# A change to a kernel

A Trainium2 kernel in raw Bass. Each change is traced through the code before it is run; then its result is given, and at the end why.

## The inputs

From the reference program:

~~~python
D_MODEL = 1024
BATCH = 1
SEQ = 1024
DEPTH = 1
DEC_BATCH = 8
DEC_SEQ = 1
PAST_LEN = 1024
PAGE_SIZE = 128
DIL_GROUPS = ((128, 1), (512, 4), (2048, 16))
N_GROUPS = len(DIL_GROUPS)
HEADS_PER_GROUP = 4
ATT_HEADS = N_GROUPS * HEADS_PER_GROUP
ATT_HEAD_DIM = 64
ATT_WIDTH = ATT_HEADS * ATT_HEAD_DIM
ATT_OUT_WIDTH = HEADS_PER_GROUP * ATT_HEAD_DIM
ALIBI_EXP = 8.0
DN_HEADS = 4
DN_HEAD_DIM = 128
DN_WIDTH = DN_HEADS * DN_HEAD_DIM
DN_CONV = 4
DN_CHUNK = 64
DT_MIN = 1e-3
DT_MAX = 1e-1
D_FF = 2816
FFN_CONV = 3
DEEPNORM_ALPHA = (2 * DEPTH) ** 0.25
DEEPNORM_BETA = (8 * DEPTH) ** -0.25
LN_EPS = 1e-5
RMS_EPS = 1e-6
OFF_DN_QKV = 3 * ATT_WIDTH
OFF_DN_Z = OFF_DN_QKV + 3 * DN_WIDTH
OFF_DN_BETA = OFF_DN_Z + DN_WIDTH
OFF_DN_A = OFF_DN_BETA + DN_HEADS
OFF_GATE = OFF_DN_A + DN_HEADS
IN_WIDTH = OFF_GATE + 2 * D_MODEL
kernel_name = 'hybrid_dilated_attn_gated_deltanet_convffn_deepnorm_step'
~~~

The reference program's inputs, by name, type and shape:

~~~text
x_prompt: float32 [1, 1024, 1024]
x_sample: float32 [8, 1, 1024]
cache_kv_w128: float32 [1, 8, 128, 2, 4, 64]
cache_kv_w512: float32 [1, 8, 512, 2, 4, 64]
cache_kv_w2048: float32 [1, 8, 1024, 2, 4, 64]
state_dn_conv: float32 [1, 8, 3, 1536]
state_dn_S: float32 [1, 8, 4, 128, 128]
state_ffn_conv: float32 [1, 8, 2, 2816]
w_in: float32 [1, 1024, 6408]
w_dn_conv: float32 [1, 4, 1536]
dn_a_log: float32 [1, 4]
dn_dt_bias: float32 [1, 4]
dn_onorm_w: float32 [1, 128]
w_att_out: float32 [1, 256, 1024]
w_dn_out: float32 [1, 512, 1024]
w_o: float32 [1, 1024, 1024]
ln1_g: float32 [1, 1024]
ln1_b: float32 [1, 1024]
w_up: float32 [1, 1024, 5632]
w_ffn_conv: float32 [1, 3, 2816]
b_ffn_conv: float32 [1, 2816]
w_down: float32 [1, 2816, 1024]
ln2_g: float32 [1, 1024]
ln2_b: float32 [1, 1024]
~~~

## The kernel

This version passes the check below. Parts that the changes do not touch are left out, as marked.

~~~python
import numpy as np
import concourse.bass as bass
from concourse import mybir
from contextlib import ExitStack
F32 = mybir.dt.float32
F32R = mybir.dt.float32r
ALU = mybir.AluOpType
ACT = mybir.ActivationFunctionType
AX = mybir.AxisListType
P = 128
D_MODEL, SEQ, SAMPLES = 1024, 1024, 8
D_FF = 2816
# ... lines 13 to 15 left out
DN_H, DN_D = 4, 128
TOK = SEQ + SAMPLES
THIRDS = 3
TW = TOK // THIRDS
# ... lines 20 to 51 left out
SPOTS, SPOT = 4, TW // 4
PAIRS = KT // 2
# ... lines 54 to 61 left out
def third(j):
    return slice(j * TW, (j + 1) * TW)
def build(nc, I, O):
    ctx = ExitStack()
    with ctx:
        def sem(name):
            return ctx.enter_context(nc.semaphore(name))
        def held(stack, name, shape, dt=F32):
            return stack.enter_context(nc.sbuf_tensor(name, shape, dt))
# ... lines 71 to 80 left out
        ident = cst[:, C_ID:C_ID + P]
# ... lines 82 to 160 left out
        late = ExitStack()
        with late:
            hh = held(late, "hh", [P, THIRDS, KT, TW], F32R)
            hl = held(late, "hl", [P, THIRDS, KT, TW], F32R)
            acc = held(late, "acc", [P, KT, TOK])
            ab = held(late, "ab", [P, 2 + TOK])
            cc = held(late, "cc", [P, TOK])
            gl = held(late, "gl", [P, TOK])
# ... lines 169 to 175 stand in the diff
            dwh = held(part, "dwh", [P, KT - 1, PIECES[-1] * P], F32R)
            dwl = held(part, "dwl", [P, KT - 1, PIECES[-1] * P], F32R)
            dws = held(part, "dws", [P, KT - 3, PIECES[-1] * P])
        U = ctx.enter_context(nc.psum_tensor("U", [P, 3, 512], F32))
        B34 = ctx.enter_context(nc.psum_tensor("B34", [P, 2, 512], F32))
        B56 = ctx.enter_context(nc.psum_tensor("B56", [P, 2, 512], F32))
# ... lines 182 to 203 left out
        sample_rows = sem("sample_rows")
        samp_in, samp_pe, samp_act, samp_dve = sem("samp_in"), sem("samp_pe"), sem("samp_act"), sem("samp_dve")
        dcst_in, dn_in, z_in, att_in = sem("dcst_in"), sem("dn_in"), sem("z_in"), sem("att_in")
# ... lines 207 to 215 stand in the diff
        last_in = [sem(f"last_in{n}") for n in range(3)]
        ds_in, ds_pe, ds_act, ds_dve, ds_scaled, ds_prod, ds_new, ds_o = (
            sem(n) for n in ("ds_in", "ds_pe", "ds_act", "ds_dve", "ds_scaled", "ds_prod", "ds_new", "ds_o"))
# ... lines 219 to 256 left out
        class Steps:
            def __init__(self, eng, s):
                self.eng, self.s, self.base, self.n = eng, s, 0, 0
            def item(self, index, per):
                self.base, self.n, self.per = index * per, 0, per
            def link(self, ins):
                self.n += 1
                ins.then_inc(self.s, 1)
                self.eng.wait_ge(self.s, self.base + self.n)
# ... lines 266 to 321 left out
        def tiles():
            u = U_GATE + EARLY
            for i, n in enumerate(BESIDE_TILE):
# ... lines 325 to 340 left out
            return tuple(h[:, f // 2 - 1].rearrange("p k t -> p (k t)")[:, c] for h in (hh, hl))
        def last_slices():
            for j in range(THIRDS):
# ... lines 344 to 349 stand in the diff
            for n in LAST_SUMS.get(s, (s - 1,)):
                SUMMED[n] = s
        def two(q):
            return slice(2 * q, 2 * q + 2)
        def ffn_tiles(eng, f0, n):
            if f0 == 0:
                yield from peeled(0, 2)
                yield from pairs(eng, 2, n - 2)
            else:
# ... lines 359 to 364 stand in the diff
            for n in PIECES:
                yield n, f0, u0, before
                f0, u0, before = f0 + n, u0 + 2 * n + KT, before + 3 * KT
        block = ctx.enter_context(nc.Block())
        @block.sync
        def _(sp):
# ... lines 371 to 453 left out
            def decays(t):
                sp.dma_start(ET[:].rearrange("p h q -> p (h q)"), g_scr[t:t + 1, :].to_broadcast([P, DN_H * P])).then_inc(
# ... lines 456 to 509 left out
            def x_of(f, n):
                sp.dma_start(acc[:, bass.ds(f, n), :], I["xT"][:, bass.ds(f, n), :]).then_inc(acc_in, 16)
# ... lines 512 to 542 left out
            for j in range(THIRDS):
                for q in range(PAIRS):
                    sp.wait_ge(ln_aff, (THIRDS + j) * PAIRS + q + 1)
                    sp.dma_start(O["y"][:, two(q), third(j)], acc[:, two(q), third(j)]).then_inc(y_stored, 16)
            sp.wait_ge(y_stored, 16 * THIRDS * PAIRS)
# ... lines 548 to 550 left out
        def _(pool):
            def low(u, par):
                pool.wait_ge(w_hi, u + 1)
                nc.gpsimd.tensor_tensor(wl[:, par, :], stage[:, par, :], wh[:, par, :].bitcast(F32),
                                        ALU.subtract).then_inc(w_lo, 1)
# ... lines 556 to 586 left out
            def root(ln, j):
                pool.wait_ge(ln_var, ln * THIRDS + j + 1)
                nc.gpsimd.tensor_tensor(lst[0:SPOT, j, 8:12], lst[0:SPOT, j, 4:8], mhalf[0:SPOT, 0:SPOTS], ALU.pow).then_inc(
                    ln_root, 1)
            def h_lows(j, q):
                pool.wait_ge(h_high, j * PAIRS + q + 1)
                nc.gpsimd.tensor_tensor(hl[:, j, two(q), :], acc[:, two(q), third(j)], hh[:, j, two(q), :].bitcast(F32),
                                        ALU.subtract).then_inc(h_low, 1)
# ... lines 595 to 597 left out
            for f in range(2, KT):
                a, b = mix_weights(f)
                pool.wait_ge(w_hi, U_MIX + f + 1)
                nc.gpsimd.tensor_tensor(b, stage[:, f % 2, :], a.bitcast(F32), ALU.subtract).then_inc(w_lo, 1)
            root(0, 0)
            root(0, 1)
# ... lines 604 to 611 left out
            root(0, 2)
# ... lines 613 to 615 left out
            for u, par, _ in pairs(pool, U_FFN + 3, U_LAST - U_FFN - 2):
                low(u, 1 - par)
            for u in range(U_LAST + 1, UNITS):
                n = u - U_LAST - 1
# ... lines 620 to 627 stand in the diff
                hi, lo = x or (xh, xl)
                for n, (k, xk) in enumerate(ks):
                    w = slice(k * P, (k + 1) * P)
                    for m, (a, b) in enumerate(((wh, hi), (wl, hi), (wh, lo))):
                        col = b[:, j, xk, :] if hi is hh else b[:, xk, third(j)]
# ... lines 633 to 644 left out
            ba_bank = (B34[0:16, 0, 0:TW], B34[0:16, 1, 0:TW], B56[0:16, 0, 0:TW])
            pe.wait_ge(wba_split, 2)
            for k in range(KT):
# ... lines 648 to 650 left out
                for j in range(THIRDS):
                    nc.tensor.matmul(ba_bank[j], wbr[:, k, :], xh[:, k, third(j)], start=first, stop=False)
                for j in range(THIRDS):
                    nc.tensor.matmul(U[:, j, 0:TW], wh[:, 0, w], xh[:, k, third(j)], start=first, stop=False)
                pe.wait_ge(w_lo, 1)
                for j in range(THIRDS):
                    nc.tensor.matmul(U[:, j, 0:TW], wl[:, 0, w], xh[:, k, third(j)], start=False, stop=False)
                pe.wait_ge(x_lo, k + 1)
                for j in range(THIRDS):
                    ins = nc.tensor.matmul(ba_bank[j], wbr[:, k, :], xl[:, k, third(j)], start=False, stop=last)
                if last:
                    ins.then_inc(ba_rows, 1)
                for j in range(THIRDS):
                    ins = nc.tensor.matmul(U[:, j, 0:TW], wh[:, 0, w], xl[:, k, third(j)], start=False, stop=last)
# ... lines 665 to 680 left out
            for b, par, g, n, prev, kind in blocks_of(pe):
# ... lines 682 to 697 left out
                for j in range(2):
                    ins = nc.tensor.transpose(B7[:, j * P:(j + 1) * P], v_st[:, j, :], ident)
# ... lines 700 to 704 left out
                for slot in range(HPG):
                    for part in range(parts):
                        c = ((slot % 2) * 2 + part) * P
                        ins = nc.tensor.transpose(B56[:, slot // 2, c:c + P], pb[:, slot, part, :], ident)
# ... lines 709 to 721 left out
            def quarter(u, par, j, c):
                if c == 0:
                    pe.wait_ge(taken, u * 3 + (j - 2))
                for m in range(4 * c, 4 * c + 4):
                    a, x = ((wh, xh), (wl, xh), (wh, xl))[m % 3]
                    k = m // 3
                    ins = nc.tensor.matmul(U[:, j, 0:TW], a[:, par, k * P:(k + 1) * P], x[:, k, third(j)],
# ... lines 729 to 825 left out
            for i, u, units in tiles():
# ... lines 827 to 867 left out
                for lv in range(LEVELS):
# ... lines 869 to 878 left out
                    elif lv == LEVELS - 2:
                        for h, n, r, c in quarter_blocks((0, 2)):
                            ins = nc.tensor.matmul(B56[QUARTER[n + 1], 1, c], Lo32[r, h, :], X[r, h, :], start=True,
                                                   stop=True)
                    else:
                        pe.wait_ge(xt_diag, i * 2 + 1)
                        for h in range(DN_H):
                            ins = nc.tensor.matmul(B56[HI, 1, h * HB:(h + 1) * HB], Loff[LO, h, :], Xw[LO, h, :],
# ... lines 887 to 892 left out
                    if lv == 5:
# ... lines 894 to 896 left out
                        for n in range(2):
                            ins = nc.tensor.transpose(B34[:, 0, n * P:(n + 1) * P], ao[:].rearrange(
                                "p h e -> p (h e)")[:, n * P:(n + 1) * P], ident)
# ... lines 900 to 906 left out
                    if lv < LEVELS - 2:
                        for h, n, r, c in quarter_blocks():
                            ins = nc.tensor.matmul(B56[r, 0, c], XTq[r, h, :], Y[r, h, :], start=True, stop=True)
# ... lines 910 to 912 left out
                    elif lv == LEVELS - 2:
                        for h, n, r, c in quarter_blocks((1,)):
                            ins = nc.tensor.matmul(B56[r, 0, c], XTq[r, h, :], Y[r, h, :], start=True, stop=True)
# ... lines 916 to 936 left out
            nc.tensor.matmul(B34[:, 1, 64:128], s64[0:64, 1, 0:1].to_broadcast([64, P]), ident[0:64, 0:64], start=True,
# ... lines 938 to 948 left out
            for n in range(8):
                h, b0 = n // 2, n % 2 * 4
                pe.wait_ge(ds_scaled, n + 1)
                bank = B56[:, n % 2, :]
                nc.tensor.matmul(bank, dcst[:, D_ONE:D_ONE + P], sdv[:, n % 2].rearrange("p i k -> p (i k)"),
                                 start=True, stop=False)
                for i in range(4):
                    col = h * SAMPLES + b0 + i
                    ins = nc.tensor.matmul(bank[:, i * P:(i + 1) * P], s64[:, 4, col:col + 1].to_broadcast([P, P]),
# ... lines 958 to 968 left out
            nc.tensor.matmul(B34[:, 1, 64:96], s64[0:32, 1, 1:2].to_broadcast([32, P]), ident[0:32, 0:32], start=True,
                             stop=True).then_inc(ds_pe, 1)
            beside.rest()
            dbank = (B34[:, 0, :], B34[:, 1, :], B56[:, 0, :])
# ... lines 973 to 981 left out
                    products(dbank[j][:, 0:TW], par, j, [(k, k) for k in range(2, 6)], (oh, ol)).then_inc(slice_done, 1)
            for f in range(2):
                branch(f, f, f == 0)
# ... lines 985 to 991 stand in the diff
                    for w in range(SPOTS):
                        a, c = j * TW + w * SPOT, 8 * j + n * SPOTS + w
# ... lines 994 to 1009 stand in the diff
                pe.wait_ge(w_lo, u + 1)
                products(U[:, j, 0:TW], par, j, ks, parts).then_inc(slice_done, 1)
            def last_later(u, n, before, last, count, read=None):
# ... lines 1013 to 1022 left out
            def mix_products(f, j, s, ks, first=True, last=True):
                a, b = mix_weights(f)
                for k in ks:
                    c = slice(k * P, (k + 1) * P)
                    for m, (w, x) in enumerate(((a, xh), (b, xh), (a, xl))):
                        ins = nc.tensor.matmul(U[:, s % 3, 0:TW], w[:, c], x[:, k, third(j)],
                                               start=first and k == ks[0] and m == 0, stop=last and k == ks[-1] and m == 2)
                return ins
            for f, j, s in mix_slices():
# ... lines 1032 to 1042 left out
                beside = {16: (ln_stats, 0), 17: (ln_stats, 1), 18: (ln_spread, 0), 19: (ln_spread, 1)}.get(s)
# ... lines 1044 to 1054 left out
            def first_tile():
                pe.wait_ge(w_lo, U_FFN + 1)
                for j in range(THIRDS):
# ... lines 1058 to 1061 left out
                    for q in range(PAIRS):
                        pe.wait_ge(h_low, j * PAIRS + q + 1)
                        ffn_slice(OPEN_A[j], 0, j, slice(2 * q, 2 * q + 2), q == 0, q == PAIRS - 1)
# ... lines 1065 to 1121 left out
        def _(act):
# ... lines 1123 to 1125 left out
            act.dma_start(bac[:], I["bac"].to_broadcast([P, 2, DN_H])).then_inc(consts_in, 16)
            def high(u, par):
                act.wait_ge(w_in[par], (u - par) * 8 + 16)
                after(act, slice_done, u * 3 - 3)
                nc.scalar.activation(wh[:, par, :], stage[:, par, :], ACT.Copy).then_inc(w_hi, 1)
            def take(u, j, dst):
                act.wait_ge(slice_done, u * 3 + (j + 1))
                nc.scalar.activation(dst, U[:, j, 0:TW], ACT.Copy).then_inc(taken, 1)
            act.wait_ge(wba_in, 16)
            nc.scalar.activation(wbr[:, :, 0:8], wba[:], ACT.Copy).then_inc(wba_split, 1)
            high(0, 0)
            for k in range(KT):
                act.wait_ge(x_in[k // 2], 16)
                nc.scalar.activation(xh[:, k, :], xraw[:, k, :], ACT.Copy).then_inc(x_hi, 1)
# ... lines 1140 to 1147 left out
            nc.scalar.activation(babuf[:, 2], babuf[:, 0], ACT.Tanh, scale=0.5).then_inc(ba_act, 1)
            nc.scalar.activation(babuf[:, 4], babuf[:, 3], ACT.Exp, scale=-1.0).then_inc(ba_act, 1)
# ... lines 1150 to 1153 left out
            for b, par, g, n, prev, kind in blocks_of(act):
# ... lines 1155 to 1167 left out
                nc.scalar.activation(vtok[:, par, :], B7[:, 0:256], ACT.Copy).then_inc(v_taken, 1)
# ... lines 1169 to 1184 left out
                nc.scalar.activation(dst, src, ACT.Copy).then_inc(pt_taken, 1)
# ... lines 1186 to 1189 left out
                if kind == "dn":
                    act.wait_ge(conv_step, f * CONV_STEPS + CONV_STEPS)
                    nc.scalar.activation(thb[:, 0:SEQ], cb[:, 0:SEQ], ACT.Tanh, scale=0.5).then_inc(conv_tanh, 1)
                elif kind == "z":
                    act.wait_ge(taken, u * 3 + 3)
                    nc.scalar.activation(thb[:], pre[:, par, 3:3 + TOK], ACT.Tanh, scale=0.5).then_inc(conv_tanh, 1)
                    if isinstance(b, int) and b == 2 * BLOCKS + 4:
                        act.wait_ge(conv_step, 12 * CONV_STEPS + SAMPLE_STEPS)
                        nc.scalar.activation(sacc[:, 1], sacc[:, 0], ACT.Tanh, scale=0.5).then_inc(sample_rows, 1)
            def start_unit(u, par):
                high(u + 1, 1 - par)
            def quarter(u, par, j, c):
                if c == 5:
# ... lines 1203 to 1205 left out
                    nc.scalar.activation(gth[:, par, third(j)], U[:, j, 0:TW], ACT.Tanh, scale=0.5).then_inc(taken, 1)
# ... lines 1207 to 1213 left out
            nc.scalar.activation(flat[:, 2048:2304], B7[0:SAMPLES, 0:256], ACT.Copy).then_inc(samp_act, 1)
            act.wait_ge(samp_act, 1)
            nc.scalar.activation(sq[:, :, 0, :], sq[:, :, 0, :], ACT.Copy, scale=HD ** -0.5).then_inc(samp_act, 1)
# ... lines 1217 to 1219 left out
            nc.scalar.activation(qb[:, 2, :], B34[:, 1, 0:256], ACT.Copy).then_inc(samp_act, 1)
# ... lines 1221 to 1230 left out
            nc.scalar.activation(oh[:, 0:2, SEQ:TOK], osp, ACT.Copy).then_inc(ao_high, 1)
# ... lines 1232 to 1237 left out
            nc.scalar.activation(onh[:], cst[:, C_ON:C_ON + 1], ACT.Copy, scale=0.5).then_inc(cf_act, 1)
            nc.scalar.activation(gT[:], B56[0:DN_H * TILES, 0, 0:P], ACT.Copy).then_inc(g_turned, 1)
# ... lines 1240 to 1246 left out
            def decayed_out(t):
                act.wait_ge(ks_done, t + 1)
                after(act, of_low, t)
                for h in range(DN_H):
                    ins = nc.scalar.activation(of[:, h, :], B34[:, 1, h * P:(h + 1) * P], ACT.Identity, bias=0.0,
                                               scale=cf[:, 1, t * DN_H + h:t * DN_H + h + 1])
                ins.then_inc(qs_taken, 1)
            def update_of(t):
                act.wait_ge(u_done, t + 1)
                nc.scalar.activation(us[:], B34[:, 0, :], ACT.Copy, scale=-1.0).then_inc(u_taken, 1)
# ... lines 1257 to 1259 left out
            def out_high(t):
                act.wait_ge(of_ready, t + 1)
                nc.scalar.activation(oh[:, 2:6, t * P:(t + 1) * P], of[:], ACT.Copy).then_inc(of_high, 1)
# ... lines 1263 to 1265 left out
            for i, u, units in tiles():
                beside = Beside(u, u % 2, units, quarter, start_unit)
                f_turn, f_keys, f_mask, f_x, f_level, f_scan = FILLS[units]
                if i < TILES:
                    act.wait_ge(front_done, i * 4 + 1)
                    nc.scalar.activation(sqk[:].rearrange("p h k -> p (h k)"), B7[:, :], ACT.Square, scale=0.5).then_inc(
# ... lines 1272 to 1285 left out
                nc.scalar.activation(sqq[:].rearrange("p h k -> p (h k)"), B56[:, 0, :], ACT.Square, scale=0.5).then_inc(
# ... lines 1287 to 1292 left out
                nc.scalar.activation(X[:], four(B56[:, 0, 0:4 * QB]), ACT.Copy).then_inc(x_taken, 1)
                beside.run(f_x)
                for lv in range(LEVELS):
                    act.wait_ge(y_done, i * LEVELS + (lv + 1))
                    if lv < LEVELS - 1:
                        nc.scalar.activation(Y[:], four(B56[:, 1, 0:4 * QB]), ACT.Copy).then_inc(y_taken, 1)
                    else:
                        nc.scalar.activation(Yw[HI], four(B56[HI, 1, 0:4 * HB]), ACT.Copy).then_inc(y_taken, 1)
                    if lv == LEVELS - 2:
# ... lines 1302 to 1304 left out
                        for n in range(2):
                            nc.scalar.activation(Xw[QUARTER[n], :, n * QB:(n + 1) * QB], X[QUARTER[n]], ACT.Copy)
                        for n in (2, 3):
                            ins = nc.scalar.activation(XTf[QUARTER[n], :, n * QB:(n + 1) * QB], XTq[QUARTER[n]], ACT.Copy)
                        ins.then_inc(xt_diag, 1)
                        for n in (0, 1):
                            ins = nc.scalar.activation(XTf[QUARTER[n], :, n * QB:(n + 1) * QB], XTq[QUARTER[n]], ACT.Copy)
# ... lines 1312 to 1325 left out
                nc.scalar.activation(oh[:, 0:2, i * P:(i + 1) * P], B34[:, 0, 0:256].rearrange(
                    "p (n k) -> p n k", n=2), ACT.Copy).then_inc(ao_high, 1)
# ... lines 1328 to 1334 left out
            nc.scalar.activation(s64[:, 0, :], sin[:, 0:8, :].rearrange("p h b -> p (h b)"), ACT.Square,
                                 scale=0.5).then_inc(ds_act, 1)
# ... lines 1337 to 1341 left out
            nc.scalar.activation(oh[:, 2:6, SEQ:TOK], sof[:], ACT.Copy).then_inc(of_high, 1)
            def merge_high(f):
                for j in range(THIRDS):
                    act.wait_ge(merged, f * 3 + (j + 1))
                    nc.scalar.activation(xh[:, bass.ds(f, 1), third(j)].squeeze(1), cc[:, third(j)], ACT.Copy,
                                         scale=0.5).then_inc(m_high, 1)
            for f, par, _ in pairs(act, 0, KT):
                high(f + (U_BRANCH + 1), 1 - par)
                merge_high(f)
            def square(f, j, s, count):
                act.wait_ge(used, count)
# ... lines 1353 to 1359 stand in the diff
                                               bias=cst[:, b + f:b + f + 1], scale=cst[:, g + f:g + f + 1])
                ins.then_inc(ln_aff, 1)
                if ln == 0:
                    act.wait_ge(ln_aff, j * PAIRS + q + 1)
                    act.wait_ge(slice_done, MIX_SLICE + 2 * KT + 4 + 2 * j)
                    nc.scalar.activation(hh[:, j, two(q), :], acc[:, two(q), third(j)], ACT.Copy).then_inc(h_high, 1)
            def mix_high(f):
                act.wait_ge(w_in[f % 2], (U_MIX + f - f % 2) * 8 + 16)
                nc.scalar.activation(mix_weights(f)[0], stage[:, f % 2, :], ACT.Copy).then_inc(w_hi, 1)
            def ffn_high(n):
                act.wait_ge(w_in[n], U_FFN * 8 + 16)
                act.wait_ge(slice_done, MIX_SLICE + 2 * KT + n + 1)
                nc.scalar.activation(wh[:, n, :], stage[:, n, :], ACT.Copy).then_inc(w_hi, 1)
# ... lines 1373 to 1375 left out
            for f, j, s in mix_slices():
# ... lines 1377 to 1381 left out
                for pair in MIX_PAIRS.get(s - 2, ()):
                    affine(0, *pair)
            for pair in ((1, 1), (1, 2), (1, 3)):
                affine(0, *pair)
            def open_copy(j):
                act.wait_ge(slice_done, U_FFN * 3 + 2 * j + 1)
                nc.scalar.activation(ab[:, 2 + j * TW:2 + (j + 1) * TW], OPEN_A[j], ACT.Copy).then_inc(a_taken, 1)
            open_copy(0)
            for q in range(PAIRS - 1):
                affine(0, 2, q)
            open_copy(1)
            affine(0, 2, PAIRS - 1)
            open_copy(2)
            for n, f0, u0, before in pieces():
                for p, par, i in ffn_tiles(act, f0, n):
# ... lines 1397 to 1400 left out
                    for j in range(0 if opening(f0, p) else THIRDS):
                        act.wait_ge(slice_done, u * 3 + (j + 1))
                        nc.scalar.activation(ab[:, 2 + j * TW:2 + (j + 1) * TW], U[:, j, 0:TW], ACT.Copy).then_inc(
# ... lines 1404 to 1409 left out
                    for j in range(THIRDS):
                        act.wait_ge(f_prod, F * 3 + (THIRDS + j + 1))
                        nc.scalar.activation(xh[:, bass.ds(p, 1), third(j)].squeeze(1), cc[:, third(j)],
                                             ACT.Copy).then_inc(f_high, 1)
# ... lines 1414 to 1418 left out
            for u in range(U_LAST + 1, UNITS):
# ... lines 1420 to 1424 left out
                src = stage[:, u % 2, 0:PIECES[-1] * P] if n < 2 else dws[:, n - 2, :]
                nc.scalar.activation(dwh[:, n, :], src, ACT.Copy).then_inc(w_hi, 1)
            act.wait_ge(f_low, FT)
# ... lines 1428 to 1436 stand in the diff
        def _(dve):
            nc.vector.memset(pre[:, 0, 0:3], 0.0).then_inc(zeroed, 1)
            nc.vector.memset(pre[:, 1, 0:3], 0.0).then_inc(conv_out, 1)
# ... lines 1440 to 1442 left out
            nc.vector.tensor_tensor(wbr[:, :, 8:16], wba[:], wbr[:, :, 0:8].bitcast(F32), ALU.subtract).then_inc(
                wba_split, 1)
            for k in range(KT):
                dve.wait_ge(x_hi, k + 1)
                nc.vector.tensor_tensor(xl[:, k, :], xraw[:, k, :], xh[:, k, :].bitcast(F32),
                                        ALU.subtract).then_inc(x_lo, 1)
            dve.wait_ge(ba_rows, 1)
            for j in range(THIRDS):
                src = (B34[0:16, 0, 0:TW], B34[0:16, 1, 0:TW], B56[0:16, 0, 0:TW])[j]
                ins = nc.vector.tensor_copy(cb[0:16, third(j)], src)
# ... lines 1453 to 1463 left out
            st.link(nc.vector.tensor_tensor(babuf[:, 1], babuf[:, 1], bac[:, 1, :].unsqueeze(1).to_broadcast(
# ... lines 1465 to 1474 left out
            st.link(nc.vector.scalar_tensor_tensor(babuf[:, 1], babuf[:, 1], -1.0, bac[:, 0, :].unsqueeze(1)
                                                   .to_broadcast([P, 9, DN_H]), ALU.mult, ALU.mult))
# ... lines 1477 to 1481 left out
            def sample_conv():
                tap = lambda i: cst[:, C_DNW:C_FFW].rearrange("p (f i) -> p f i", i=4)[:, :, i].unsqueeze(2).to_broadcast(
# ... lines 1484 to 1489 left out
            for b, par, g, n, prev, kind in blocks_of(dve):
# ... lines 1491 to 1495 left out
                for dst, tile, scale in ((q_st[:], 0, HD ** -0.5), (k_st[:, par], 2, 1.0)):
                    ins = nc.vector.tensor_scalar(packed(dst, g), cols(qkv[:, t + tile:t + tile + 2, 0:SEQ], g, n),
                                                  scale, None, ALU.mult)
# ... lines 1499 to 1597 left out
            nc.vector.tensor_tensor(ol[:, 0:2, SEQ:TOK], B34[:, 1, 0:2 * SAMPLES].rearrange("p (n b) -> p n b", n=2),
                                    oh[:, 0:2, SEQ:TOK].bitcast(F32), ALU.subtract).then_inc(ao_low, 1)
# ... lines 1600 to 1602 left out
            nc.vector.tensor_tensor(cf[:, 3, 0:32], B7[:, 32:64], cf[:, 0, 0:32], ALU.subtract).then_inc(cf_dve, 1)
# ... lines 1604 to 1658 left out
            def residual(t):
# ... lines 1660 to 1662 left out
                nc.vector.tensor_tensor(heads4(us[:]), heads4(us[:]), vp[:, t % 2], ALU.subtract).then_inc(r_ready, 1)
# ... lines 1664 to 1683 left out
            def out_low(t):
                dve.wait_ge(of_high, t + 1)
                nc.vector.tensor_tensor(ol[:, 2:6, t * P:(t + 1) * P], of[:], oh[:, 2:6, t * P:(t + 1) * P].bitcast(F32),
                                        ALU.subtract).then_inc(of_low, 1)
            decay_rows(0)
            for i, _, _ in tiles():
# ... lines 1690 to 1707 left out
                for lv in range(LEVELS):
# ... lines 1709 to 1711 left out
                    if lv < LEVELS - 1:
                        dve.wait_ge(z_done, i * (LEVELS - 1) + (lv + 1))
                        if lv < LEVELS - 2:
                            nc.vector.tensor_tensor(X[:], X[:], four(B56[:, 0, 0:4 * QB]), ALU.add).then_inc(x_added, 1)
                        else:
                            r = QUARTER[1]
                            nc.vector.tensor_copy(Xw[r, :, 0:QB], four(B56[r, 0, 0:4 * QB])).then_inc(x_added, 1)
# ... lines 1719 to 1730 left out
                    if lv == 0:
# ... lines 1732 to 1737 left out
                        nc.vector.tensor_tensor(amx[:, 1:4, :], abuf[:, :, :, 65], amx[:, 0, :].unsqueeze(1)
                                                .to_broadcast([P, 3, 4]), ALU.subtract).then_inc(ae_ready, 1)
# ... lines 1740 to 1742 left out
                    if lv == 2:
                        dve.wait_ge(ae_exp, i + 1)
                        w3 = amx[:, 1:4, :].unsqueeze(3).to_broadcast([P, 3, 4, 65])
# ... lines 1746 to 1750 left out
                    if lv == 3:
# ... lines 1752 to 1756 left out
                        nc.vector.tensor_tensor(ao[:], abuf[:, 0, :, 0:64], amx[:, 4, :].unsqueeze(2).to_broadcast(
# ... lines 1758 to 1763 left out
                nc.vector.tensor_tensor(ol[:, 0:2, i * P:(i + 1) * P], B34[:, 0, 0:256].rearrange(
                    "p (n k) -> p n k", n=2), oh[:, 0:2, i * P:(i + 1) * P].bitcast(F32), ALU.subtract).then_inc(ao_low, 1)
# ... lines 1766 to 1768 left out
            by_b = lambda ap: ap.unsqueeze(1).to_broadcast([SAMPLES, SAMPLES, DN_H])
            eye8 = ident[0:SAMPLES, 0:SAMPLES].unsqueeze(2).to_broadcast([SAMPLES, SAMPLES, DN_H])
# ... lines 1771 to 1785 left out
            across = lambda ap: ap.unsqueeze(2).to_broadcast([P, 4, P])
# ... lines 1787 to 1790 left out
            def decayed(n):
# ... lines 1792 to 1794 left out
                nc.vector.tensor_tensor(sdv[:, n % 2], same(ident), by(5, 0), ALU.mult).then_inc(ds_scaled, 1)
            decayed(0)
            for n in range(8):
# ... lines 1798 to 1801 left out
                st.link(nc.vector.tensor_tensor(sdv[:, n % 2], heads4(B56[:, n % 2, :]), by(4, 32), ALU.mult))
# ... lines 1803 to 1814 left out
            nc.vector.tensor_tensor(ol[:, 2:6, SEQ:TOK], sof[:], oh[:, 2:6, SEQ:TOK].bitcast(F32),
                                    ALU.subtract).then_inc(of_low, 1)
            dbank = (B34[:, 0, :], B34[:, 1, :], B56[:, 0, :])
            dve.wait_ge(state_stored, 16 * (1 + DN_H))
            dve.wait_ge(of_low, TILES + 1)
            for f, par, i in pairs(dve, 0, KT):
                dve.wait_ge(gates_in[par], (f - par) * 8 + 16)
                after(dve, m_low, f * 3)
                for j in range(THIRDS):
                    dve.wait_ge(slice_done, (f + U_BRANCH) * 3 + (j + 1))
                    nc.vector.scalar_tensor_tensor(cc[:, third(j)], gates[:, par, 0, third(j)], 1.0,
                                                   U[:, j, 0:TW], ALU.add, ALU.mult)
                    dve.wait_ge(merged, f * 3 + j)
                    nc.vector.scalar_tensor_tensor(mt, gates[:, par, 1, third(j)], 1.0,
                                                   dbank[j][:, 0:TW], ALU.add, ALU.mult).then_inc(used, 1)
                    dve.wait_ge(used, f * 3 + (j + 1))
                    nc.vector.tensor_tensor(cc[:, third(j)], cc[:, third(j)], mt, ALU.add).then_inc(merged, 1)
                for j in range(THIRDS):
                    dve.wait_ge(m_high, f * 3 + (j + 1))
                    x = (slice(None), bass.ds(f, 1), third(j))
# ... lines 1835 to 1841 stand in the diff
                dve.wait_ge(used, count)
                a, t, p = acc[:, f, third(j)], total[:, third(j)], power[:, third(j)]
                ls.link(nc.vector.tensor_tensor(t, acc[:, 0, third(j)] if f == 1 else t, a, ALU.add))
                dve.wait_ge(ln_sq, squares)
                ins = nc.vector.tensor_tensor(p, p, ab[:, s % 3 * TW:(s % 3 + 1) * TW], ALU.add)
                if f == KT - 1:
                    ins.then_inc(ln_sum, 1)
                else:
# ... lines 1850 to 1869 stand in the diff
                if s in (17, 18):
                    ln_moments(0, s - 17)
# ... lines 1872 to 1879 stand in the diff
            ln_moments(0, 2)
# ... lines 1881 to 1887 stand in the diff
            dve.wait_ge(fstate_in, 16)
            dve.wait_ge(f_zero, 1)
            for n, f0, u0, before in pieces():
                for p, par, i in ffn_tiles(dve, f0, n):
# ... lines 1892 to 1910 left out
                    for j in range(THIRDS):
                        dve.wait_ge(slice_done, u * 3 + (2 * j + 2 if opening(f0, p) else 3 + j + 1))
                        g = OPEN_B[j] if opening(f0, p) else U[:, j, 0:TW]
                        nc.vector.tensor_tensor(cc[:, third(j)], gl[:, third(j)], g, ALU.mult).then_inc(f_prod, 1)
                    dve.wait_ge(f_high, F * 3 + 3)
                    x = (slice(None), bass.ds(p, 1), slice(None))
                    nc.vector.tensor_tensor(xl[x].squeeze(1), cc[:], xh[x].squeeze(1).bitcast(F32),
                                            ALU.subtract).then_inc(f_low, 1)
                if f0 + n == FT:
                    break
                for f, par, i in pairs(dve, 0, KT):
                    for j in range(THIRDS):
                        dve.wait_ge(slice_done, (f + (u0 + 2 * n)) * 3 + (j + 1))
                        a = acc[:, bass.ds(f, 1), third(j)].squeeze(1)
                        nc.vector.scalar_tensor_tensor(a, a, ALPHA if f0 == 0 else 1.0, U[:, j, 0:TW], ALU.mult,
                                                       ALU.add).then_inc(used, 1)
                dve.wait_ge(used, before + 3 * KT)
            for j, f, s in last_slices():
                dve.wait_ge(slice_done, 3 * U_LAST + s + 1)
# ... lines 1930 to 1937 stand in the diff
                for pair in LAST_PAIRS.get(s, ()):
# ... lines 1939 to 1947 stand in the diff
    out = {}
    xs = np.concatenate([g("x_prompt")[0], g("x_sample")[:, 0]], 0)
    out["xT"] = np.ascontiguousarray(xs.T.reshape(KT, P, TOK).transpose(1, 0, 2))
# ... lines 1951 to 1966 left out
    for i in range(KT):
        put(win, 0, KT, OFF_GATE + i * P)
        put(win, 0, KT, OFF_GATE + D_MODEL + i * P)
# ... lines 1970 to 1994 left out
    cst[:, C_INV] = 1.0 / D_MODEL
# ... lines 1996 to 2003 left out
    for grp, (win_, d) in enumerate(DIL):
# ... lines 2005 to 2014 left out
    for grp, name in enumerate(("cache_kv_w128", "cache_kv_w512", "cache_kv_w2048")):
# ... lines 2016 to 2041 left out
def gather(r):
    y = r["y"].transpose(2, 1, 0).reshape(TOK, D_MODEL)
# ... lines 2044 to 2062 left out
    ins = {name[3:]: nc.dram_tensor(name, a.shape, mybir.dt.from_np(a.dtype), kind="ExternalInput").ap()
           for name, a in arrays.items()}
# ... lines 2065 to 2069 left out
~~~

## The check

Each version is built for the chip and then run in the instruction-level simulator with its race detector on. The run must end, and the outputs must be finite and agree with the reference within bounds. A version can fail by a data race, a semaphore race, a deadlock, NaN or inf, wrong values, a read of memory that it has not written, or a refusal by the build. The simulator fills memory that was never written with NaN and refuses most reads of bytes that still belong to an earlier tile.

## Change 1, to the kernel above

~~~diff
--- before.py
+++ after.py
@@ -169,7 +169,8 @@
             fstate = held(late, "fstate", [P, FT, SAMPLES, 2])
             ftails = held(late, "ftails", [P, FT, 10])
             fs_pad = held(late, "fs_pad", [P, 1])
-            lst = held(late, "lst", [P, THIRDS, 16])
+            lst = held(late, "lst", [P, THIRDS, 12])
+            inv = held(late, "inv", [P, P])
             mt = ab[:, 0:TW]
             total, power = cc, gl
         with ExitStack() as part:
@@ -207,9 +208,9 @@
         used = sem("used")
         gates_in = [sem("gates_in0"), sem("gates_in1")]
         merged, m_high, m_low, acc_in = sem("merged"), sem("m_high"), sem("m_low"), sem("acc_in")
-        ln_sq, ln_sum, ln_stat, ln_var, ln_root, ln_mean, ln_wide, ln_cent, ln_aff, h_high, h_low, ln_step = (
+        ln_sq, ln_sum, ln_stat, ln_var, ln_root, ln_mean, ln_wide, ln_cent, ln_aff, h_high, h_low, ln_step, ln_pool, pool_step, ln_copied = (
             sem(n) for n in ("ln_sq", "ln_sum", "ln_stat", "ln_var", "ln_root", "ln_mean", "ln_wide", "ln_cent", "ln_aff",
-                             "h_high", "h_low", "ln_step"))
+                             "h_high", "h_low", "ln_step", "ln_pool", "pool_step", "ln_copied"))
         fstate_in, f_zero, a_taken, f_step, f_gelu, f_prod, f_high, f_low = (
             sem(n) for n in ("fstate_in", "f_zero", "a_taken", "f_step", "f_gelu", "f_prod", "f_high", "f_low"))
         y_stored, ftail_stored = sem("y_stored"), sem("ftail_stored")
@@ -344,6 +345,9 @@
                 for f in range(KT):
                     yield j, f, j * KT + f
         LAST_PAIRS = {13: ((0, 0),), 14: ((0, 1),), 16: ((0, 2), (0, 3)), 19: ((1, 0),), 20: ((1, 1),), 21: ((1, 2),)}
+        LAST_AFFINE = {14: ((0, 0),), 15: ((0, 1),), 17: ((0, 2), (0, 3)), 20: ((1, 0),), 21: ((1, 1),), 22: ((1, 2),)}
+        POOL_PAIRS = ((2, 3),)
+        LN_CENTRED = (PAIRS, THIRDS * PAIRS + PAIRS)
         LAST_SUMS = {5: (0, 1), 6: (2, 3), 7: (4, 5), 8: (6, 7), 15: (14, 15), 16: (), 22: (21, 22), 23: (23,)}
         SUMMED = {}
         for s in range(5, 3 * KT):
@@ -359,6 +363,7 @@
                 yield from pairs(eng, 0, n)
         def opening(f0, p):
             return f0 == 0 and isinstance(p, int) and p == 0
+        LN_BANKS = ((B34[:, 0, :], B34[:, 1, :]), (B56[:, 0, :], B56[:, 1, :]), (B34[:, 0, :], B34[:, 1, :]))
         OPEN_A, OPEN_B = (U[:, 0, 0:TW], U[:, 2, 0:TW], U[:, 0, 0:TW]), (U[:, 1, 0:TW], B7[:, 0:TW], U[:, 2, 0:TW])
         def pieces():
             f0, u0, before = 0, U_FFN, 3 * (U_FFN - U_BRANCH)
@@ -620,8 +625,19 @@
                 pool.wait_ge(w_hi, u + 1)
                 src = stage[:, u % 2, 0:PIECES[-1] * P] if n < 2 else dws[:, n - 2, :]
                 nc.gpsimd.tensor_tensor(dwl[:, n, :], src, dwh[:, n, :].bitcast(F32), ALU.subtract).then_inc(w_lo, 1)
-            for j in range(THIRDS):
-                root(1, j)
+            def centre(n):
+                j, q = POOL_PAIRS[n]
+                a = acc[:, two(q), third(j)]
+                mean, scale = (x[:, third(j)].unsqueeze(1).to_broadcast([P, 2, TW]) for x in (total, power))
+                pool.wait_ge(ln_copied, 1)
+                nc.gpsimd.tensor_tensor(a, a, mean, ALU.subtract).then_inc(pool_step, 1)
+                pool.wait_ge(pool_step, n + 1)
+                pool.wait_ge(ln_copied, 2)
+                nc.gpsimd.tensor_tensor(a, a, scale, ALU.mult).then_inc(ln_pool, 1)
+            root(1, 0)
+            root(1, 1)
+            root(1, 2)
+            centre(0)
         @block.tensor
         def _(pe):
             def products(dst, par, j, ks, x=None, first=True, last=True):
@@ -985,7 +1001,7 @@
             for f, par, _ in pairs(pe, 2, KT - 2):
                 branch(f, par, False)
             pe.wait_ge(m_low, 3 * KT - 3)
-            spread = ((B34[:, 0, :], B34[:, 1, :]), (B56[:, 0, :], B56[:, 1, :]), (B34[:, 0, :], B34[:, 1, :]))
+            spread = LN_BANKS
             def ln_stats(ln, j):
                 pe.wait_ge(ln_sum, ln * THIRDS + j + 1)
                 for n, src in enumerate((total, power)):
@@ -994,16 +1010,15 @@
                         ins = nc.tensor.matmul(B7[0:SPOT, c:c + 1], src[:, a:a + SPOT], cst[:, C_INV:C_INV + 1],
                                                start=True, stop=True)
                 ins.then_inc(ln_stat, 1)
+                if j == 2:
+                    pe.wait_ge(ln_cent, LN_CENTRED[ln])
+                nc.tensor.matmul(spread[j][0][:, 0:TW], inv[:], total[:, third(j)], start=True, stop=True).then_inc(ln_mean, 1)
             def ln_spread(ln, j):
-                if j == 2:
-                    pe.wait_ge(ln_cent, ln * THIRDS * PAIRS + PAIRS)
-                for n, ready in enumerate((ln_root, ln_mean)):
-                    pe.wait_ge(ready, ln * THIRDS + j + 1)
-                    for w in range(SPOTS):
-                        c = 8 + n * SPOTS + w
-                        ins = nc.tensor.matmul(spread[j][n][:, w * SPOT:(w + 1) * SPOT],
-                                               lst[0:SPOT, j, c:c + 1].to_broadcast([SPOT, P]), ident[0:SPOT, 0:SPOT],
-                                               start=True, stop=True)
+                pe.wait_ge(ln_root, ln * THIRDS + j + 1)
+                for w in range(SPOTS):
+                    ins = nc.tensor.matmul(spread[j][1][:, w * SPOT:(w + 1) * SPOT],
+                                           lst[0:SPOT, j, 8 + w:9 + w].to_broadcast([SPOT, P]), ident[0:SPOT, 0:SPOT],
+                                           start=True, stop=True)
                 ins.then_inc(ln_wide, 1)
             def from_used(u, par, j, n, parts, ks):
                 pe.wait_ge(used, n)
@@ -1353,7 +1368,10 @@
                 dst = power[:, third(j)] if f == 0 else ab[:, s % 3 * TW:(s % 3 + 1) * TW]
                 nc.scalar.activation(dst, acc[:, f, third(j)], ACT.Square).then_inc(ln_sq, 1)
             def affine(ln, j, q):
-                act.wait_ge(ln_cent, (ln * THIRDS + j) * PAIRS + q + 1)
+                if ln == 1 and (j, q) in POOL_PAIRS:
+                    act.wait_ge(ln_pool, POOL_PAIRS.index((j, q)) + 1)
+                else:
+                    act.wait_ge(ln_cent, (ln * THIRDS + j) * PAIRS + q + 1)
                 for f in (2 * q, 2 * q + 1):
                     g, b = (C_G1, C_B1) if ln == 0 else (C_G2, C_B2)
                     ins = nc.scalar.activation(acc[:, f, third(j)], acc[:, f, third(j)], ACT.Identity,
@@ -1428,9 +1446,12 @@
             for j, f, s in last_slices():
                 n = s if f < 4 else max(s, SUMMED[s - 3] + 1)
                 square(f, j, s, LAST_USED - 3 * KT + n + 1)
-                for pair in LAST_PAIRS.get(s - 1, ()):
+                for pair in LAST_AFFINE.get(s, ()):
                     affine(1, *pair)
             affine(1, 1, PAIRS - 1)
+            for n, ready in ((0, ln_mean), (1, ln_wide)):
+                act.wait_ge(ready, 2 * THIRDS)
+                nc.scalar.activation((total, power)[n][:, third(2)], LN_BANKS[2][n][:, 0:TW], ACT.Copy).then_inc(ln_copied, 1)
             for q in range(PAIRS):
                 affine(1, 2, q)
         @block.vector
@@ -1835,7 +1856,7 @@
                     nc.vector.scalar_tensor_tensor(xl[x].squeeze(1), cc[:, third(j)], 0.5, xh[x].squeeze(1).bitcast(F32),
                                                    ALU.mult, ALU.subtract).then_inc(m_low, 1)
             ls = Steps(dve, ln_step)
-            spread = ((B34[:, 0, :], B34[:, 1, :]), (B56[:, 0, :], B56[:, 1, :]), (B34[:, 0, :], B34[:, 1, :]))
+            spread = LN_BANKS
             def ln_sums(f, j, s, count, squares):
                 if f == 0:
                     return
@@ -1850,20 +1871,24 @@
                     ls.link(ins)
             def ln_moments(ln, j):
                 dve.wait_ge(ln_stat, ln * THIRDS + j + 1)
-                mean, var, scratch = lst[0:SPOT, j, 0:4], lst[0:SPOT, j, 4:8], lst[0:SPOT, j, 12:16]
+                mean, var, scratch = lst[0:SPOT, j, 0:4], lst[0:SPOT, j, 4:8], lst[0:SPOT, j, 8:12]
                 ls.link(nc.vector.tensor_copy(lst[0:SPOT, j, 0:8], B7[0:SPOT, 8 * j:8 * j + 8]))
                 ls.link(nc.vector.tensor_tensor(scratch, mean, mean, ALU.mult))
                 nc.vector.scalar_tensor_tensor(var, var, LN_EPS, scratch, ALU.add, ALU.subtract).then_inc(ln_var, 1)
-            def ln_means(ln, j):
-                dve.wait_ge(ln_root, ln * THIRDS + j + 1)
-                nc.vector.tensor_tensor(lst[0:SPOT, j, 12:16], lst[0:SPOT, j, 0:4], lst[0:SPOT, j, 8:12],
-                                        ALU.mult).then_inc(ln_mean, 1)
-            def ln_centre(ln, j, q):
+            def spread_of(ln, j, n):
+                return spread[j][n][:, 0:TW].unsqueeze(1).to_broadcast([P, 2, TW])
+            def ln_shift(ln, j, q):
+                dve.wait_ge(ln_mean, ln * THIRDS + j + 1)
+                a = acc[:, two(q), third(j)]
+                ls.link(nc.vector.tensor_tensor(a, a, spread_of(ln, j, 0), ALU.subtract))
+            def ln_scale(ln, j, q):
                 dve.wait_ge(ln_wide, ln * THIRDS + j + 1)
                 a = acc[:, two(q), third(j)]
-                r, m = (bank[:, 0:TW].unsqueeze(1).to_broadcast([P, 2, TW]) for bank in spread[j])
-                ls.link(nc.vector.tensor_tensor(a, a, r, ALU.mult))
-                nc.vector.tensor_tensor(a, a, m, ALU.subtract).then_inc(ln_cent, 1)
+                nc.vector.tensor_tensor(a, a, spread_of(ln, j, 1), ALU.mult).then_inc(ln_cent, 1)
+            def ln_centre(ln, j, q):
+                ln_shift(ln, j, q)
+                ln_scale(ln, j, q)
+            nc.vector.memset(inv[:], 1.0 / D_MODEL)
             dve.wait_ge(acc_in, 16 * (KT - 1))
             for f, j, s in mix_slices():
                 dve.wait_ge(slice_done, MIX_SLICE + s + 1)
@@ -1872,8 +1897,6 @@
                 a = acc[:, f, third(j)]
                 nc.vector.scalar_tensor_tensor(a, a, ALPHA, U[:, s % 3, 0:TW], ALU.mult, ALU.add).then_inc(used, 1)
                 ln_sums(f, j, s, MIX_USED + s + 1, s + 1)
-                if s in (17, 18):
-                    ln_means(0, s - 17)
                 for pair in MIX_PAIRS.get(s, ()):
                     ln_centre(0, *pair)
             ln_centre(0, 1, 2)
@@ -1881,7 +1904,6 @@
             ln_centre(0, 1, 3)
             nc.vector.memset(ab[:, 0:2], 0.0).then_inc(f_zero, 1)
             nc.vector.memset(fs_pad[:], 0.0).then_inc(f_prod, THIRDS)
-            ln_means(0, 2)
             for q in range(PAIRS):
                 ln_centre(0, 2, q)
             fs = Steps(dve, f_step)
@@ -1930,8 +1952,6 @@
                 a = acc[:, f, third(j)]
                 if s in (10, 17):
                     ln_moments(1, s // 16)
-                if s in (11, 18):
-                    ln_means(1, s // 16)
                 nc.vector.tensor_tensor(a, a, U[:, s % 3, 0:TW], ALU.add).then_inc(used, 1)
                 for n in LAST_SUMS.get(s, (s - 1,) if s > 5 else ()):
                     ln_sums(n % KT, n // KT, n, LAST_USED - 3 * KT + n + 1, THIRDS * KT + n + 1)
@@ -1939,9 +1959,10 @@
                     ln_centre(1, *pair)
             ln_centre(1, 1, PAIRS - 1)
             ln_moments(1, 2)
-            ln_means(1, 2)
-            for q in range(PAIRS):
-                ln_centre(1, 2, q)
+            for q in range(PAIRS - 1):
+                ln_shift(1, 2, q)
+            for q in range(PAIRS - 1):
+                ln_scale(1, 2, q)
 def layout(x):
     f = np.float32
     g = lambda n: np.asarray(x[n])
~~~

### Trace

1. Hunks in order.
   - `lst` goes 16 to 12 columns; `inv` [P,P] is added.
   - New semaphores: `ln_pool`, `pool_step`, `ln_copied`.
   - New tables: `LAST_AFFINE`, `POOL_PAIRS`, `LN_CENTRED`, `LN_BANKS`.
   - Pool gains `centre(0)` after the roots.
   - PE: `ln_stats` adds a matmul of `inv` by `total` into `spread[j][0]`, which increments `ln_mean`; `ln_spread` writes only `spread[j][1]`.
   - ACT: `affine` waits on `ln_pool` for pair (2,3); two copies go from B34 to `total` and `power`.
   - DVE: scratch moves to columns 8:12, `ln_means` goes, centring becomes shift then scale, and `inv` is memset.

2. Space: `inv` adds 512 bytes per partition and `lst` loses 3*4*4 = 48, so 464 net. The total cannot be formed from the printed lines.

3. Is `inv` written before PE reads it? `nc.vector.memset(inv[:], 1.0 / D_MODEL)` stands before the mix loop with no increment. PE reads it after `pe.wait_ge(ln_sum, ln * THIRDS + j + 1)`, and `ln_sum` is raised by a later DVE add. The Trainium skill calls the VectorE queue strict FIFO, with a next op not started until the pipe empties, so that add's completion covers the memset. The earlier owners of these bytes are not printed. DVE has by then waited for `state_stored`, `of_low` and every branch slice.

4. Does scratch at 8:12 collide with the root's output? DVE writes mean squared there, and the `var` instruction reads it and raises `ln_var`. Only then does Pool's `root` write 8:12. For ln=1, DVE overwrites 8:12 after its own ln=0 centring waited for `ln_wide`, raised after PE read those columns. Ordered both ways.

5. `ln_mean` counts: PE raises it once per `ln_stats`, in order (0,0) to (1,2), giving 1 to 6. DVE waits for `ln * THIRDS + j + 1`: 1 for the first, 4 for (1,0), 6 for (1,2). The increment is on the matmul itself, so it marks completion. `total` is complete by then, since its add is linked before the `power` add that raises `ln_sum`.

6. Is `spread[j][0]` now written too early?
   - For j=0, B34 bank 0 was last read by the branch merges; `ln_sum` of 1 comes from DVE after those.
   - For j=1, B56 bank 0 has the same closure through `ln_sum` of 2.
   - For j=2, B34 bank 0 is reused after `pe.wait_ge(ln_cent, LN_CENTRED[ln])`: 4 for ln=0 and 16 for ln=1, the former wait's values. For ln=1, `LAST_PAIRS` entries 13, 14 and 16 give `ln_cent` 13, 14, 15, 16, exactly the j=0 pairs.
   - The order in `MIX_PAIRS` for ln=0 is left out, but that count is unchanged.

   While DVE shifts from B34 bank 0, PE may write the scale into bank 1, a different bank.

7. Does the moved wait deadlock? In `ln_stats(1, 2)`, `ln_stat` is raised before the wait on `ln_cent`, so `ln_moments(1, 2)` can run. The centring for 16 needs `ln_wide` 4, raised by an earlier spread. For ln=0, `ln_stats(0, 2)` needs the four j=0 centrings, which depend on the spread at slice 18. No cycle appears.

8. What did the removed waits cover? The old `ln_spread` waited on DVE's `ln_means`. The new one waits on `ln_root`, which follows `ln_var`, which follows DVE's read of B7, so later writes to B7 stay ordered. Lost with `ln_means(0, 2)` is an order after `ln_centre(0, 1, 3)`, a reader of B56; the next printed write there is `ln_stats(1, 1)`, behind `ln_sum` of 5 from DVE.

9. Does the FFN overwrite `cc` while PE's mean matmul still reads `total`? DVE enters the FFN only after `ln_shift` for (0,2) waited for `ln_mean` 3, and PE's earlier matmuls finish in program order.

10. Arithmetic: the old form was a*r - mean*r and the new one is (a - mean)*r, the same value. The matmul with every `inv` entry 1/1024 puts the column mean on all 128 partitions. Its 344 columns fit one 512-column bank. Each shift is linked, so its scale follows its completion.

11. `LAST_AFFINE` against the old `LAST_PAIRS.get(s - 1)`: the old keys 13, 14, 16, 19, 20, 21 shifted by one are 14, 15, 17, 20, 21, 22, with the same pairs. ACT's order is unchanged.

12. The tail on ACT: it waits for `ln_mean` 6, copies B34 bank 0 into `total[:, third(2)]`, waits for `ln_wide` 6, then copies bank 1 into `power[:, third(2)]`. Could PE still read those SBUF columns? The matmul that raises `ln_mean` 6 is the last reader of `total`, and the stats matmuls that read `power` precede it. DVE's writes precede `ln_sum` 6.

13. Pool: `root(1, 2)` precedes `centre(0)`, so `ln_wide` 6 does not hang on Pool's own later wait. `centre` touches acc features 6 and 7, third 2. Their DVE writes reach Pool through `ln_sum`, PE, `ln_mean`, ACT and `ln_copied`; ACT's squares precede its copies. The subtract raises `pool_step` to 1, which is awaited before the multiply; `ln_copied` 2 covers `power`. All operands are in SBUF, legal for GpSimd.

14. Final counts: DVE centres (2,0), (2,1), (2,2), giving `ln_cent` 21, 22, 23, as `affine` expects. Pair (2,3) waits for `ln_pool` 1. ACT raises `ln_aff` in the old order, so the y stores match.

15. Do ACT and DVE meet in a bank? DVE's `ln_shift(1, 2, q)` and ACT's first copy both wait for `ln_mean` 6 and both read B34 bank 0; `ln_scale` and the second copy do likewise in bank 1. Nothing orders them. The Trainium skill says two engines reading one bank and quadrant together raise a collision on silicon, reads included. No printed line separates these. Both are reads, though, so no value depends on their order; as a data race over bytes there is no conflicting write, and PE writes neither bank afterwards. Whether the simulator's detector counts paired reads is not settled by the code.

16. Forecast: values, counts and write orders hold throughout. The riskiest new access is ACT's read of B34 beside DVE's. Against writes it is closed by `act.wait_ge(ready, 2 * THIRDS)`; against DVE's simultaneous reads it stays open, the one way to a bank conflict. A pass is more likely than that conflict being reported.

Verdict before the run: it passes the check (chance of passing: 66 in 100).

### Result

The version failed with a data race.

~~~text
PsumBankConflict: PSUM bank conflict (core 0): Activation READ(B34) and the earlier DVE READ(B34) both use PSUM bank 3, partitions 0-31, and nothing orders them: the earlier instruction is DVE instruction #1566 and engine Activation is only synchronized with DVE instructions through #1562.
Prior Instruction I-16513 : DVE TensorTensor wait:S[ln_mean]>=6 out=[dt.float32@acc_set+688:[[8256, 128], [1032, 2], [1, 344]]] in=[dt.float32@acc_set+688:[[8256, 128], [1032, 2], [1, 344]], dt.float32@B34_set:[[1024, 128], [0, 2], [1, 344]]] op=AluOpType.subtract  update:S[ln_step]++1
Current Instruction I-12862 : ACT Activation wait:S[ln_mean]>=6 out=[dt.float32@cc_set+688:[[1032, 128], [1, 344]]] in=[dt.float32@B34_set:[[1024, 128], [1, 344]], 0, 1, 0] func=ActivationFunctionType.Copy  update:S[ln_copied]++1
~~~

## Trying a fix

Step 15 found it: DVE #1566 is the first `ln_shift(1, 2, q)`, ACT I-12862 the first copy, both released by `ln_mean` 6 into PSUM bank 3, which is B34 bank 0. DVE must await `ln_copied` 1 before shifting and, for bank 1's twin, 2 before scaling.

~~~diff
--- before.py
+++ after.py
@@ -1960,6 +1960,8 @@
             ln_centre(1, 1, PAIRS - 1)
             ln_moments(1, 2)
+            dve.wait_ge(ln_copied, 1)
             for q in range(PAIRS - 1):
                 ln_shift(1, 2, q)
+            dve.wait_ge(ln_copied, 2)
             for q in range(PAIRS - 1):
                 ln_scale(1, 2, q)
~~~

Each ACT copy now completes before DVE reads the same bank, so both pairs of reads are ordered. No cycle forms: `ln_var` 6 is raised before the new waits, and the copies need only `ln_mean` 6, `ln_wide` 6 and earlier centrings. Counts and space stay unchanged; ACT alone raises `ln_copied`, in order. The remaining risk is a fault in the Pool tail that the conflict hid, which looks small. Chance of passing: 90 in 100.

The patched version passed the check.

The run confirms that the two waits leave no conflict that the check reports, though the patched version was not run on a chip. The patch cures the fault and keeps Pool's `centre`. It gives up the freedom of DVE's shifts and scales to start before ACT's copies end. ACT could instead wait for DVE's last shift and last scale. No run tested the two waits separately, but the code shows that the second is needed as well: `ln_wide` 6 releases both ACT's second copy and DVE's scales into bank 1, and `ln_copied` 1 orders only the first copy.

## Why change 1 failed

The deciding rule, in the Trainium skill's PSUM page, is that two engines may not be in one bank and quadrant together, reads included. Before the change DVE was the only reader of these banks in the tail, so its wait on PE was order enough. A chip would be harmed too if the reads overlap: that page reports error 1004 and wrong data for colliding ScalarE and VectorE reads.

The trace in hindsight. Step 15 found the exact pair and then let it go: "Both are reads, though, so no value depends on their order". That sentence is false on the rule the step had just cited, since colliding readers mostly get wrong data on silicon. The step also left open whether the detector "counts paired reads"; the code alone does not settle that, and the run showed that the detector counts them. Step 16 then ranked an unordered pair, released by one increment, below a pass. The printed `ln_shift(1, 2, q)` and ACT's loop of two copies sufficed to see that no wait lay between them.

Step 3 leans on FIFO order and the pipe drain to carry the `inv` memset to PE. The drain is not a data-visibility fence; the firmer closing is that later linked DVE steps and their waits lie between the memset and `ln_sum`. Step 12 ordered PE's reads and DVE's writes of the copies' SBUF destinations against ACT, but not DVE's reads of the PSUM banks that the copies read. The patched version supplies that order through `ln_copied`.

To carry over. When a change lets a second engine access a PSUM bank and quadrant that another engine already uses, look for a wait that orders the two accesses; a shared wait on the producer releases two readers together, and on trn2 overlapping reads collide too.
